# A change to a kernel

A Trainium2 kernel in Tile for eight cores. Each change is traced through the code before it is run; then its result is given, and at the end why.

## The inputs

From the reference program:

~~~python
D_MODEL = 1024
BATCH = 1
SEQ = 512
DEPTH = 1
D_MIX = D_MODEL
MLSTM_WIDTH = D_MIX // 2
N_MLSTM_HEADS = 4
HEAD_DIM = MLSTM_WIDTH // N_MLSTM_HEADS
POOL_WIDTH = D_MIX - MLSTM_WIDTH
POOL_WINDOWS = (2, 4, 8, 16)
N_POOL_GROUPS = len(POOL_WINDOWS)
POOL_GROUP_DIM = POOL_WIDTH // N_POOL_GROUPS
CONV_WIDTH = 4
CHUNK = 64
D_FF = 2816
EPS = 1e-6
OFF_QK = 0
OFF_V = 2 * MLSTM_WIDTH
OFF_O = 3 * MLSTM_WIDTH
OFF_G = 4 * MLSTM_WIDTH
OFF_P = OFF_G + 2 * N_MLSTM_HEADS
D_IN_PROJ = OFF_P + POOL_WIDTH
kernel_name = "hymba_mlstm_pool_macaron"
_drawn_inputs = setup_float32
def setup_float32(seed: int = 0) -> dict:
    key = jax.random.key(0)
    ks = jax.random.split(key, 24)
    nrm = lambda k, shape, scale: jax.random.normal(k, shape, jnp.float32) * scale
    gain = lambda k, shape: 1.0 + 0.1 * jax.random.normal(k, shape, jnp.float32)
    col_scale = jnp.ones((D_IN_PROJ,), jnp.float32).at[OFF_G:OFF_P].set(0.1)
    w_in = nrm(ks[5], (DEPTH, D_MODEL, D_IN_PROJ), D_MODEL ** -0.5) * col_scale
    b_i = nrm(ks[6], (DEPTH, N_MLSTM_HEADS), 0.1)
    b_f = jnp.linspace(3.0, 6.0, N_MLSTM_HEADS, dtype=jnp.float32)[None, :] + nrm(ks[7], (DEPTH, N_MLSTM_HEADS), 0.1)
    return {
        "x": nrm(ks[0], (BATCH, SEQ, D_MODEL), 1.0),
        "ffn1_norm": gain(ks[1], (DEPTH, D_MODEL)),
        "ffn1_w_gate": nrm(ks[2], (DEPTH, D_MODEL, D_FF), D_MODEL ** -0.5),
        "ffn1_w_up": nrm(ks[3], (DEPTH, D_MODEL, D_FF), D_MODEL ** -0.5),
        "ffn1_w_down": nrm(ks[4], (DEPTH, D_FF, D_MODEL), D_FF ** -0.5),
        "mix_norm": gain(ks[8], (DEPTH, D_MODEL)),
        "w_in": w_in,
        "b_gates": jnp.concatenate([b_i, b_f], axis=-1),
        "conv_w": nrm(ks[9], (DEPTH, CONV_WIDTH, 2 * MLSTM_WIDTH), CONV_WIDTH ** -0.5),
        "conv_b": nrm(ks[10], (DEPTH, 2 * MLSTM_WIDTH), 0.01),
        "mh_norm": gain(ks[11], (DEPTH, MLSTM_WIDTH)),
        "pool_w": nrm(ks[12], (DEPTH, N_POOL_GROUPS, POOL_GROUP_DIM, POOL_GROUP_DIM), POOL_GROUP_DIM ** -0.5),
        "pool_scale": gain(ks[13], (DEPTH, POOL_WIDTH)),
        "w_out": nrm(ks[14], (DEPTH, D_MIX, D_MODEL), D_MIX ** -0.5),
        "ffn2_norm": gain(ks[15], (DEPTH, D_MODEL)),
        "ffn2_w_gate": nrm(ks[16], (DEPTH, D_MODEL, D_FF), D_MODEL ** -0.5),
        "ffn2_w_up": nrm(ks[17], (DEPTH, D_MODEL, D_FF), D_MODEL ** -0.5),
        "ffn2_w_down": nrm(ks[18], (DEPTH, D_FF, D_MODEL), D_FF ** -0.5),
        "final_norm": gain(ks[19], (D_MODEL,)),
    }
def setup_float32(seed=0):
    import zlib
    import numpy as np
    out = dict(_drawn_inputs(seed))
    spreads = {}
    factors = {'conv_b': 24.57}
    for name, (base, spread) in spreads.items():
        noise = np.random.default_rng([zlib.crc32(name.encode()), seed]).standard_normal(out[name].shape)
        drawn = base * np.exp(spread * noise) if base else spread * noise
        out[name] = __import__('jax').numpy.asarray(drawn.astype(out[name].dtype))
    for name, factor in factors.items():
        out[name] = (out[name] * factor).astype(out[name].dtype)
    return out
def setup_inputs():
    return {k: jnp.asarray(v).astype(jnp.bfloat16) for k, v in setup_float32(0).items()}
~~~

## The kernel

This version passes the check below. Parts that the changes do not touch are left out, as marked.

~~~python
import contextlib
import ml_dtypes
import numpy as np
import concourse.bass as bass
from concourse import mybir
BF = mybir.dt.bfloat16
F32 = mybir.dt.float32
ALU = mybir.AluOpType
ACT = mybir.ActivationFunctionType
AX = mybir.AxisListType
ALL = ("core_a", "core_b", "hbm")
HEAD = ("core_a", "core_b")
EPS = 1e-6
PAD = 16
HT = 256
W = PAD + HT
MS = [128, 128, 96]
CLAMP = -40.0
def input_shard_spec():
    return {
        "mix_norm": (None, ALL),
        "ffn2_norm": (None, ALL),
# ... lines 23 to 57 left out
    grp = (s // 4 == t // 4).astype(np.float32) / 1024.0
    sel16 = np.zeros((128, 4, 64), np.float32)
    for h in range(4):
        for r in range(8):
            for q in range(16):
                sel16[r * 16 + q, h, q * 4 + h] = 0.5
    return ident, mask, band, tri, sel.reshape(128, 1024), grp, sel16.reshape(128, 256)
def kernel(tc, ins, outs):
    nc = tc.nc
    out = outs[0]
    bf = ml_dtypes.bfloat16
    ident_np, mask_np, band_np, tri_np, sel_np, grp_np, sel16_np = _tables()
    t_ident = nc.inline_tensor(ident_np.astype(bf), name="t_ident")
    t_sel = nc.inline_tensor(sel_np.astype(bf), name="t_sel")
    t_sel16 = nc.inline_tensor(sel16_np.astype(bf), name="t_sel16")
    t_grp = nc.inline_tensor(grp_np, name="t_grp")
    t_mask = nc.inline_tensor(mask_np.astype(bf), name="t_mask")
    t_tri = nc.inline_tensor(tri_np.astype(bf), name="t_tri")
    t_bown = nc.inline_tensor(np.ascontiguousarray(band_np[:, :, 16:, :].transpose(0, 2, 1, 3)).reshape(8, 128, 256).astype(bf), name="t_bown")
    t_half = nc.inline_tensor((np.arange(8, dtype=np.int32) % 2 * 128).reshape(8, 1), name="t_half")
    hist_np = np.zeros((8, 128, 256), np.float32)
    hist_np[:, :16] = band_np[:, :, :16, :].transpose(0, 2, 1, 3).reshape(8, 16, 256)
    t_bhist = nc.inline_tensor(hist_np.astype(bf), name="t_bhist")
    ET = mybir.EngineType
    with contextlib.ExitStack() as es:
        es.enter_context(tc.manual_schedule(engines={ET.PE, ET.Activation, ET.DVE, ET.Pool, ET.SP}))
        const = es.enter_context(tc.sbuf_pool(name="const", bufs=1))
        wts = es.enter_context(tc.sbuf_pool(name="wts", bufs=1))
        comm = es.enter_context(tc.sbuf_pool(name="comm", bufs=1))
        work = es.enter_context(tc.sbuf_pool(name="work", bufs=2))
        ps = es.enter_context(tc.psum_pool(name="ps", bufs=1))
        def ctile(name, shape, dt=F32):
            return const.tile(shape, dt, name=name)
        def halves(name, shape, dt=BF, pool=comm):
            return [pool.tile(shape, dt, name=f"{name}{i}") for i in range(2)]
        def mm_tile(name, shape, dt=F32):
            return ps.tile(shape, dt, name=name, tag="mm", bufs=4)
        def acc_tile(name, shape, dt=F32):
            return ps.tile(shape, dt, name=name, tag="acc", bufs=2)
        def sm_tile(name, shape, dt=F32):
            return ps.tile(shape, dt, name=name, tag="sm", bufs=2)
        pay1 = halves("pay1", [128, W])
        rcv1 = halves("rcv1", [128, 8, W])
        pay2 = halves("pay2", [128, HT])
        rcv2 = halves("rcv2", [128, 8, HT])
        sts1 = halves("sts1", [1, W])
        str1 = halves("str1", [128, W])
        sts2 = halves("sts2", [1, HT])
        str2 = halves("str2", [128, HT])
        ys = halves("ys", [128, 8, HT])
        yr = halves("yr", [128, 8, HT])
        hps_ = halves("hps", [128, 128])
        hpr = halves("hpr", [128, 8, 128])
        hms_ = halves("hms", [128, 128])
        hmr = halves("hmr", [128, 8, 128])
        x2s = halves("x2s", [128, HT])
        x2r = comm.tile([128, 8, 32], BF, name="x2r")
        zs = [[ys[p][:, j * 4:(j + 1) * 4, :].rearrange("p a f -> p (a f)") for j in range(2)] for p in range(2)]
        zr = [[comm.tile([128, 1024], BF, name=f"zr{p}{j}") for j in range(2 - p)] for p in range(2)]
        zh = halves("zh", [128, 512])
        fs = comm.tile([128, 256], BF, name="fs")
        fr = comm.tile([128, 8, 256], BF, name="fr")
        fs16 = halves("fsq", [64, 256])
        fr16 = halves("frq", [64, 8, 256])
        def rng(v, hi):
            return nc.s_assert_within(v, 0, hi, skip_runtime_bounds_check_because="the core index is in range(8)")
        def kp(ap):
            return ap.rearrange("(k p) d -> p k d", p=128)
        def wtile(name, shape):
            return wts.tile(shape, BF, name=name)
        identb = ctile("identb", [128, 128], BF)
        vecg = ctile("vecg", [128, 128], BF)
        vecs = ctile("vecs", [128, 128], BF)
        warm = ctile("warm", [128, 128], BF)
        nc.vector.memset(warm[:], 0.0)
        nc.vector.memset(vecg[:], 0.0)
        nc.gpsimd.memset(vecs[:], 0.0)
        xt_tok = [ctile(f"xtok{j}", [128, 1024], BF) for j in range(4)]
        wg1, wu1 = wtile("wg1", [128, 8, 352]), wtile("wu1", [128, 8, 352])
        wg2, wu2 = wtile("wg2", [128, 8, 352]), wtile("wu2", [128, 8, 352])
        wd1, wd2 = wtile("wd1", [128, 3, 1024]), wtile("wd2", [128, 3, 1024])
# ... lines 139 to 143 left out
        def load_down(t, src):
            return [nc.sync.dma_start(out=t[:, 0:2, :], in_=src[0, 0:256, :].rearrange("(k p) d -> p k d", p=128)),
                    nc.sync.dma_start(out=t[0:96, 2, :], in_=src[0, 256:352, :])]
# ... lines 147 to 164 left out
        nc.sync.dma_start(out=vecs[19:20, :], in_=ins["ffn2_norm"][:])
        ghalf = ctile("ghalf", [1, 1], mybir.dt.int32)
        nc.sync.dma_start(out=ghalf[:], in_=t_half[bass.ds(pid, 1), :])
        xsl = ctile("xsl", [128, 4, 128], BF)
# ... lines 169 to 176 left out
        onesb = ctile("onesb", [128, 128], BF)
        first = ctile("first", [128, 1])
        meanb = ctile("meanb", [128, 128], BF)
        nc.gpsimd.memset(meanb[:], 2.0 ** -10)
# ... lines 181 to 183 left out
        floor = ctile("floor", [128, HT])
        nc.vector.memset(c40[:], -CLAMP)
        nc.vector.memset(floor[:], -3e38)
        nc.gpsimd.memset(onesb[:], 1.0)
        nc.gpsimd.memset(first[:], 0.0)
        nc.gpsimd.memset(first[0:1, :], 1.0)
        for t in (*str1, *str2):
            nc.gpsimd.memset(t[:], 0.0)
# ... lines 192 to 202 left out
        def bcast(o, i, **kw):
            sem = next(sem_iter)
            inc = cc.remote_dma_broadcast_einops(o, i, remote_sem=sem, **kw)
            cc.wait_inc(sem, inc, acquire=[o])
            return cc.last_trigger
        SYNC = mybir.DependencyInfo(mybir.DependencyClass.Sync, mybir.DependencyReason.DATA)
        def after(dmas, trig):
            for d in dmas:
                tc.add_manual_dep(d.ins, trig.ins.name, SYNC, reason="dma turn")
        def warmup(n):
            wps = acc_tile("warm_ps", [128, 512])
            for i in range(n):
                nc.tensor.matmul(wps[:].rearrange("p (a f) -> p a f", a=4), lhsT=warm[:], rhs=warm[:].unsqueeze(1).to_broadcast([128, 4, 128]), start=(i == 0), stop=(i == n - 1))
        def rsqrt_act(dst, src, tmp):
            nc.scalar.activation(tmp, src, ACT.Ln, bias=epst[0:src.shape[0], :])
            nc.scalar.activation(dst, tmp, ACT.Exp, scale=-0.5)
        nc.scalar.preload_act_table_set("natural_log_exp_and_others")
# ... lines 220 to 227 left out
        CSP = 544
# ... lines 229 to 231 left out
        def norm_sq(p, b, act=True, dve=True):
            j = p * 2 + b
            if b == 0 and xss2[p] is None:
                xss2[p] = work.tile([128, 2], F32, name="xss2")
            sq = ys[b][:, p * 4:p * 4 + 4, :].rearrange("p a f -> p (a f)")
            if act:
                nc.scalar.activation(sq[:, 0:CSP], xt_tok[j][:, 0:CSP], ACT.Square, scale=2.0 ** -5, accum_out=xss[:, j:j + 1])
            if dve:
                nc.vector.scalar_tensor_tensor(sq[:, CSP:1024], xt_tok[j][:, CSP:1024], 2.0 ** -10, xt_tok[j][:, CSP:1024], ALU.mult, ALU.mult,
                                               accum_out=xss2[p][:, b:b + 1])
        def norm_hl(p, eng=nc.vector):
            cols = slice(p * 2, p * 2 + 2)
            eng.tensor_tensor(xss[:, cols], xss[:, cols], xss2[p][:], ALU.add)
            hl = xhl[p] = work.tile([128, 2, 2], BF, name="xhl")
            eng.tensor_copy(hl[:, :, 0], xss[:, cols])
            eng.tensor_tensor(hl[:, :, 1], xss[:, cols], hl[:, :, 0], ALU.subtract)
        xrb = [None, None]
        def norm_rb(p, mm=None):
            if mm is not False:
                rp = xrb[p] = acc_tile("rb_ps", [128, HT])
                for b in range(2):
                    for q in range(2):
                        nc.tensor.matmul(rp[:, b * 128:(b + 1) * 128], lhsT=xhl[p][:, b, q:q + 1].to_broadcast([128, 128]), rhs=identb[:],
                                         start=(b == 0 and q == 0), stop=(b == 1 and q == 1), skip_group_check=True)
            if mm is not True:
                rsqrt_act(rb1[p][:], xrb[p][:], work.tile([128, HT], F32, name="rb_ln", bufs=1)[:])
        def transpose_x(p, ks, mk=mm_tile):
            t = mk("xt_ps", [128, len(ks), HT], BF)
            for i, k in enumerate(ks):
                for b in range(2):
                    nc.tensor.transpose(t[:, i, b * 128:(b + 1) * 128], xt_tok[p * 2 + b][:, k * 128:(k + 1) * 128], identb)
            return t
        def transpose_ev(p, ks, t, dve):
            for i, k in enumerate(ks):
                if k in dve:
                    nc.vector.tensor_scalar(hT1[p][:, k, :], t[:, i, :], g1[:, k:k + 1], None, ALU.mult)
                else:
                    nc.scalar.mul(hT1[p][:, k, :], t[:, i, :], g1[:, k:k + 1])
# ... lines 270 to 273 left out
        def proj_mm(dst, w, m, src, ks=range(8)):
            n = MS[m]
            for k in ks:
                nc.tensor.matmul(dst[0:n, :], lhsT=w[:, k, m * 128:m * 128 + n], rhs=src[:, k, :],
                                 start=(k == 0), stop=(k == 7))
        def glu_gate_dve(st, rb=None, twice=False):
# ... lines 280 to 282 left out
            c = work.tile([128, HT], F32, name="glu_c", bufs=3)
            cr = c
            if rb is None:
                nc.vector.tensor_scalar_max(c[0:n, :], pair[0:n, 0, :], CLAMP)
            else:
                cr = work.tile([128, HT], F32, name="glu_cr", bufs=3)
                nc.vector.tensor_tensor(cr[0:n, :], pair[0:n, 0, :], rb[0:n, :], ALU.mult)
                nc.vector.tensor_scalar_max(c[0:n, :], cr[0:n, :], CLAMP)
                if twice:
                    nc.gpsimd.tensor_tensor(cr[0:n, :], c[0:n, :], rb[0:n, :], ALU.mult)
                else:
                    cr = c
            st[1].append([c, cr, None, None])
        def glu_act(st, m, i):
            n = MS[m]
            c = st[1][m][0]
            if i == 0:
                e = st[1][m][3] = work.tile([128, HT], F32, name="glu_e", bufs=3)
# ... lines 301 to 305 left out
            else:
                g = st[1][m][2] = work.tile([128, HT], F32, name="glu_s", bufs=3)
                nc.scalar.activation(g[0:n, :], e[0:n, :], ACT.Exp, scale=-1.0)
        def glu_gate_act(st, m):
            for i in range(3):
                glu_act(st, m, i)
        def glu_w(st, m):
            n = MS[m]
            _, cr, g, _ = st[1][m]
            nc.vector.tensor_tensor(g[0:n, :], cr[0:n, :], g[0:n, :], ALU.mult)
        def up_part(pair, m, cg, act, perm):
            n = MS[m]
            w = cg[2]
            if perm:
                v = "p (S j q) -> p S j q"
                nc.vector.tensor_tensor(
                    act[0:n, m, :].rearrange("p (j S q) -> p S j q", S=8, j=2),
                    pair[0:n, 1, :].rearrange(v, S=8, j=2), w[0:n, :].rearrange(v, S=8, j=2), ALU.mult)
            else:
                nc.vector.tensor_tensor(act[0:n, m, :], pair[0:n, 1, :], w[0:n, :], ALU.mult)
        def glu_gate_mm(st, w, src):
            m = len(st[0])
            pair = mm_tile("gu_ps", [128, 2, HT])
            proj_mm(pair[:, 0, :], w, m, src)
            st[0].append(pair)
        def glu_gate_ew(st, rb=None, twice=False):
            m = len(st[1])
            glu_gate_dve(st, rb, twice)
            glu_gate_act(st, m)
            if m:
                glu_w(st, m - 1)
        def glu_gate(st, w, src, rb=None, twice=False):
            glu_gate_mm(st, w, src)
            glu_gate_ew(st, rb, twice)
        def glu_up(m, st, w, src, act, perm=False, mid=None, at=4):
            if mid is None:
                proj_mm(st[0][m][:, 1, :], w, m, src)
            else:
                proj_mm(st[0][m][:, 1, :], w, m, src, range(at))
                mid()
                proj_mm(st[0][m][:, 1, :], w, m, src, range(at, 8))
            up_part(st[0][m], m, st[1][m], act, perm)
            if m == 0:
                glu_w(st, 2)
        def down1_mm(p, pr):
            tiles = [mm_tile("y_ps", [128, 2, HT]) for _ in range(2)]
            for ks in ((0, 1), (2,)):
                for i in range(2):
                    for h in range(2):
                        m = pr * 4 + i * 2 + h
                        for k in ks:
                            n = MS[k]
                            nc.tensor.matmul(tiles[i][:, h, :], lhsT=wd1[0:n, k, m * 128:(m + 1) * 128], rhs=act1[p][0:n, k, :],
                                             start=(h == 0 and k == 0), stop=(k == 2), skip_group_check=True)
            return tiles
        def down1_ev(p, pr, i, tiles):
            dst = ys[p][:, pr * 4 + i * 2:pr * 4 + i * 2 + 2, :]
            if i == 0:
                nc.scalar.copy(dst, tiles[i][:])
                return None
            return nc.vector.tensor_copy(dst, tiles[i][:])
        def down1_send(p):
            bcast(yr[p][:], ys[p][:], rearrange="R p S f -> S p R f")
# ... lines 369 to 371 left out
        groups = ((0, 1), (2, 3), (4, 5), (6,), (7,))
        xts = [(acc_tile if ks[0] == 7 else mm_tile)("xt_ps", [128, len(ks), HT], BF) for ks in groups]
        vg_ps = sm_tile("vg_ps", [128, 128], BF)
        for b in range(2):
            for ks, t in zip(groups, xts):
# ... lines 377 to 380 left out
        nc.vector.tensor_copy(g1[:], vg_ps[:, 0:32])
        norm_rb(0, mm=True)
        for ks, t in zip(groups, xts):
            transpose_ev(0, ks, t, (0, 1, 4, 5, 6, 7))
        norm_rb(0, mm=False)
        sa = ([mm_tile("gu_ps", [128, 2, HT]) for _ in range(3)], [])
        for m, lo in ((0, 0), (1, 0), (0, 4), (2, 0), (1, 4), (2, 4)):
            proj_mm(sa[0][m][:, 0, :], wg1, m, hT1[0], range(lo, lo + 4))
        for m in range(3):
            glu_gate_dve(sa, rb1[0], True)
        for m, i in ((0, 0), (0, 1), (1, 0), (0, 2), (1, 1), (2, 0), (1, 2), (2, 1), (2, 2)):
            glu_act(sa, m, i)
# ... lines 393 to 417 left out
        norm_rb(1)
        vt_ps = sm_tile("vt_ps", [128, 128], BF)
        nc.tensor.transpose(vt_ps[:], vecs[:], identb)
        vec = ctile("vec", [128, 32])
        nc.vector.tensor_copy(vec[:], vt_ps[:, 0:32])
        bq, bk = vec[:, 8:9], vec[:, 9:10]
        gm, g2 = vec[:, 18:19], vec[:, 19:20]
        dconv = ctile("dconv", [128, 8, 128], BF)
        def conv_diag(lo):
            for i in range(lo, lo + 4):
                nc.gpsimd.tensor_scalar(dconv[:, i, :], identb[:], vec[:, i:i + 1], 1.0, ALU.mult, ALU.mult)
        conv_diag(4)
        nc.vector.tensor_scalar_mul(halfb[:], identb[:], 0.5)
# ... lines 431 to 440 left out
        def prep():
            dyn["r"] = nc.vector.snap(rng(dv_pid, 7) * 128)
            nc.vector.tensor_scalar_add(bqk[:], vec[:, 8:10], -CLAMP)
            nc.vector.tensor_copy(bsel[:].unsqueeze(2), bg[:].rearrange("p (a h) -> p a h", a=2)[:, :, bass.ds(dv_h, 1)])
            nc.vector.tensor_scalar_add(bfc[:], bsel[:, 1:2], -CLAMP)
            for a in range(2):
                nc.vector.tensor_copy(wsel[:, :, a:a + 1], wgt[:, :, bass.ds(dv_h + 4 * a, 1)])
        after([nc.sync.dma_start(out=wv[:], in_=kp(win[:, bass.ds(hoff + 1024, 128)]))], trig_a)
# ... lines 449 to 451 left out
        nc.scalar.mul(xTg[:], xs_ps[:], gm)
        x1 = halves("x1", [128, HT], F32, pool=const)
        x1g = halves("x1g", [128, HT], F32, pool=const)
        def stat_sq(src):
            sq = work.tile([128, HT], BF, name="sq", bufs=1)
            nc.scalar.activation(sq[:], src, ACT.Square)
            return sq
        def stat_send(sq, sts, strv, off=0):
            sp = sm_tile("ssq_ps", [128, HT])
            nc.tensor.matmul(sp[:], lhsT=onesb[:], rhs=sq[:], start=True, stop=True)
            t = nc.scalar.copy(sts[:, off:off + HT], sp[0:1, :])
            bcast(strv[0:8, :], sts[:], repeat="R p f -> S (R p) f")
            return t
        trigs = []
        def reduce1(p):
            rp = acc_tile("red_ps", [128, HT])
            for r in range(8):
                nc.tensor.matmul(rp[:], lhsT=halfb[:], rhs=yr[p][:, r, :], start=(r == 0), stop=(r == 7))
            cols = slice(p * HT, (p + 1) * HT)
            if p == 1:
                nc.vector.tensor_copy(pay1[1][:, 0:PAD], pay1[0][:, HT:W])
            t = nc.vector.scalar_tensor_tensor(pay1[p][:, PAD:W], rp[:], gm, xTg[:, cols], ALU.mult, ALU.add)
            bcast(rcv1[p][:], pay1[p][:], repeat="R p f -> S p R f")
            if p == 0:
                t = reduce1_x(p, rp)
            return t, rp
        def reduce1_x(p, rp):
            return nc.vector.tensor_tensor(x1[p][:], rp[:], xT[:, p * HT:(p + 1) * HT], ALU.add)
        for m in range(3):
            glu_gate_mm(sb_, wg1, hT1[1])
            glu_gate_dve(sb_, rb1[1], True)
            if m < 2:
                glu_gate_act(sb_, m)
        reduce1(0)
        sq0 = stat_sq(x1[0][:])
        glu_gate_act(sb_, 2)
        glu_w(sb_, 0)
# ... lines 489 to 496 left out
        after([nc.sync.dma_start(out=wop[:, :, 0:128], in_=kp(win[:, bass.ds(hoff + 1536, 128)]))], trigs[0])
# ... lines 498 to 520 left out
        H = [{}, {}]
        def stats(strv, rb_dst, rt_dst, off=0):
            rp = acc_tile("rb_ps", [128, HT + 4])
            if off:
                nc.tensor.matmul(rp[:, 0:HT], lhsT=meanb[:], rhs=strv[:, off:off + HT], start=True, stop=True)
            else:
                nc.tensor.matmul(rp[:, 0:HT].rearrange("p (S j q) -> p S j q", S=8, j=2), lhsT=meanb[:],
                                 rhs=strv[:].rearrange("r (j S q) -> r S j q", S=8, j=2), start=True, stop=True)
            if off:
                views = [strv[:, PAD:PAD + 128], strv[:, PAD + 128:W], strv[:, bass.ds(pe_g + PAD, 128)], strv[:, bass.ds(pe_g, 128)]]
            else:
                views = [strv[:, 0:128], strv[:, 128:HT]]
            n = len(views)
            for b in range(n):
                nc.tensor.matmul(rp[:, HT + b:HT + b + 1], lhsT=views[b], rhs=meanb[:, 0:1], start=True, stop=True)
            if off:
                rsqrt_act(rt_dst, rp[:, HT:HT + n], work.tile([128, 4], F32, name="rt_ln")[:, 0:n])
            ln = H[0]["ln"] = work.tile([128, HT], F32, name="rb_ln", bufs=1)
            nc.scalar.activation(ln[:], rp[:, 0:HT], ACT.Ln, bias=epst[:])
            if not off:
                H[0]["rp"] = rp
                stats_rb(rb_dst)
        def stats_rt(rt_dst):
            rsqrt_act(rt_dst, H[0]["rp"][:, HT:HT + 2], work.tile([128, 4], F32, name="rt_ln")[:, 0:2])
        def stats_rb(rb_dst):
            nc.scalar.activation(rb_dst, H[0]["ln"][:], ACT.Exp, scale=-0.5)
        def wk1(name, shape, dt=F32):
            return work.tile(shape, dt, name=name, bufs=1)
        def a_g(p):
            g = H[p]["g"] = sm_tile("g_ps", [128, 2, 2])
            for b in range(2):
                for k in range(8):
                    nc.tensor.matmul(g[:, b, :], lhsT=rcv1[p][:, k, PAD + b * 128:PAD + (b + 1) * 128], rhs=wsel[:, k, :],
                                     start=(k == 0), stop=(k == 7))
        def a_gate1(p):
            d = H[p]
            rt = rtk[p][:, 0:2].unsqueeze(2)
            z, zi, c, m0, l = [d.setdefault(n, wk1("g" + n, [128, 2])) for n in ("z", "zi", "c", "m0", "l")]
            hl = d["hl"] = wk1("ghl", [128, 2, 4], BF)
            nc.vector.tensor_tensor(z[:].unsqueeze(2), d["g"][:, :, 1:2], rt, ALU.mult)
            nc.vector.tensor_tensor(zi[:].unsqueeze(2), d["g"][:, :, 0:1], rt, ALU.mult)
            nc.vector.tensor_scalar(c[:], z[:], bsel[:, 1:2], CLAMP, ALU.add, ALU.max)
            nc.scalar.activation(c[:], c[:], ACT.Exp, scale=-1.0)
            stats_rb(rbm[p][:, PAD:W])
            nc.scalar.activation(l[:], c[:], ACT.Ln, bias=1.0)
        def a_gate1b(p):
            d = H[p]
            z, zi, m0, hl = d["z"], d["zi"], d["m0"], d["hl"]
            nc.vector.tensor_scalar(zi[:], zi[:], bsel[:, 0:1], None, ALU.add)
            nc.vector.tensor_scalar(m0[:], z[:], bfc[:], 0.0, ALU.add, ALU.min)
            nc.vector.tensor_copy(hl[:, :, 2:3], zi[:].unsqueeze(2))
            nc.vector.tensor_tensor(hl[:, :, 3:4], zi[:].unsqueeze(2), hl[:, :, 2:3], ALU.subtract)
        def a_gate2(p, st):
            d = H[p]
            hl = d["hl"]
            if st == 0:
                nc.vector.tensor_tensor(d["l"][:], d["l"][:], d["m0"][:], ALU.subtract)
            elif st == 1:
                nc.vector.tensor_copy(hl[:, :, 0:1], d["l"][:].unsqueeze(2))
            else:
                nc.vector.tensor_tensor(hl[:, :, 1:2], d["l"][:].unsqueeze(2), hl[:, :, 0:1], ALU.subtract)
        def a_erep(p):
            d = H[p]
            hl = d["hl"]
            e = d["e"] = mm_tile("e_ps", [128, HT])
            first = True
            for b in range(2):
                for q in range(4):
                    lh = hl[:, b, q:q + 1].to_broadcast([128, 128])
                    if q >= 2:
                        o, r = e[:, b * 128:(b + 1) * 128], identb[:]
                    elif b == 0:
                        o, r = e[:], trib[:]
                    else:
                        o, r = e[:, 128:HT], trib[:, 0:128]
                    nc.tensor.matmul(o, lhsT=lh, rhs=r, start=first, stop=(b == 1 and q == 3), skip_group_check=True)
                    first = False
            n = d["n"] = sm_tile("n_ps", [128, 3])
            for b in range(2):
                for q in range(2):
                    nc.tensor.matmul(n[:, b:b + 1], lhsT=trib[:, 0:128], rhs=hl[:, b, q:q + 1], start=(q == 0), stop=(b == 0 and q == 1))
                    if b == 1:
                        nc.tensor.matmul(n[:, 1:2], lhsT=onesb[:], rhs=hl[:, 0, q:q + 1], start=False, stop=(q == 1))
            if p == 0:
                for b in range(2):
                    for q in range(2):
                        nc.tensor.matmul(n[:, 2:3], lhsT=onesb[:], rhs=hl[:, b, q:q + 1], start=(b == 0 and q == 0), stop=(b == 1 and q == 1))
        def a_ncol(p):
            d = H[p]
            nf = d["nf"] = work.tile([128, 3], F32, name="nf", bufs=2)
            w = 3 if p == 0 else 2
            nc.vector.tensor_copy(nf[:, 0:w], d["n"][:, 0:w])
            nc.vector.tensor_tensor(ecol[p][:, 2 * p:2 * p + 2], nf[:, 0:2], d["zi"][:], ALU.add)
            if p == 1:
                nc.vector.tensor_scalar(ecol[1][:, 0:2], ecol[0][:], H[0]["nf"][:, 2:3], None, ALU.subtract)
        def a_M(p):
            init = 0.0
            if p == 1:
                mi = wk1("minit", [128, 1])
                nc.vector.tensor_scalar(mi[:], Mr[0][:, HT - 1:HT], H[0]["nf"][:, 2:3], None, ALU.subtract)
                init = mi[:]
            nc.vector.tensor_tensor_scan(Mr[p][:], H[p]["e"][:], floor[:], init, ALU.max, ALU.max)
        def a_k(p, ks=range(8)):
            if ks[0] == 0:
                H[p]["k"] = mm_tile("k_ps", [128, HT])
            kk = H[p]["k"]
            for k in ks:
                nc.tensor.matmul(kk[:], lhsT=wk[:, k, :], rhs=rcv1[p][:, k, PAD:W], start=(k == 0), stop=(k == 7))
        def a_q(p):
            qq = H[p]["q"] = mm_tile("q_ps", [128, 132])
            for k in range(8):
                nc.tensor.matmul(qq[:], lhsT=wq[:, k, :], rhs=rcv1[p][:, k, bass.ds(pe_g + 12, 132)], start=(k == 0), stop=(k == 7))
        def a_uk(p):
            if p == 1:
                nc.vector.tensor_copy(rbm[1][:, 0:PAD], rbm[0][:, HT:W])
                nc.vector.tensor_copy(uk[1][:, 1:4], uk[0][:, HT + 1:HT + 4])
            return nc.vector.tensor_tensor(uk[p][:, 4:4 + HT], H[p]["k"][:], rbm[p][:, PAD:W], ALU.mult)
        def a_uq(p):
            uq = H[p]["uq"] = wk1("uq", [128, 132], BF)
            nc.vector.tensor_tensor(uq[:], H[p]["q"][:], rbm[p][:, bass.ds(dv_g + 12, 132)], ALU.mult)
        def a_v(p):
            vp = H[p]["vp"] = mm_tile("v_ps", [128, 2, 128])
            for b in range(2):
                for k in range(8):
                    nc.tensor.matmul(vp[:, b, :], lhsT=rcv1[p][:, k, PAD + b * 128:PAD + (b + 1) * 128], rhs=wv[:, k, :],
                                     start=(k == 0), stop=(k == 7))
        def a_vx(p):
            for b in range(2):
                nc.vector.tensor_scalar(vx[:, p * 2 + b, 0:128], H[p]["vp"][:, b, :], rtk[p][:, b:b + 1], None, ALU.mult)
        def a_ou(p):
            R = rcv1[p]
            ou = H[p]["ou"] = acc_tile("ou_ps", [128, 256])
            for k in range(8):
                nc.tensor.matmul(ou[:], lhsT=R[:, k, bass.ds(pe_g + PAD, 128)], rhs=wop[:, k, :], start=(k == 0), stop=(k == 7))
        def a_uh(p):
            R = rcv1[p]
            uh = H[p]["uh"] = sm_tile("uh_ps", [128, 128])
            for k in range(8):
                nc.tensor.matmul(uh[:], lhsT=R[:, k, bass.ds(pe_g, 128)], rhs=wop[:, k, 128:256], start=(k == 0), stop=(k == 7))
        def a_og(p, st):
            og = H[p].setdefault("og", None) or H[p].update(og=wk1("og", [128, 128])) or H[p]["og"]
            if st == 0:
                nc.scalar.activation(og[:], H[p]["ou"][:, 0:128], ACT.Relu, scale=rtk[p][:, 2:3], bias=c40[:])
            elif st == 1:
                nc.scalar.activation(og[:], og[:], ACT.Exp, scale=-1.0, bias=c40[:])
            elif st == 2:
                nc.scalar.activation(og[:], og[:], ACT.Ln, bias=1.0)
            else:
                nc.scalar.activation(og[:], og[:], ACT.Exp, scale=-1.0)
        def a_pu(p):
            uo = H[p]["uo"] = wk1("uo", [128, 128], BF)
            nc.scalar.mul(uo[:], H[p]["ou"][:, 128:256], rtk[p][:, 2:3])
        def a_puh(p):
            uh = H[p]["uhs"] = wk1("uhs", [128, 128], BF)
            nc.scalar.mul(uh[:], H[p]["uh"][:], rtk[p][:, 3:4])
        def a_pool1(p):
            pp = sm_tile("pool_ps", [128, 128])
            nc.tensor.matmul(pp[:], lhsT=H[p]["uo"][:], rhs=bown[:, p * 128:(p + 1) * 128], start=True, stop=False)
            nc.tensor.matmul(pp[:], lhsT=H[p]["uhs"][:], rhs=bhist[:, p * 128:(p + 1) * 128], start=False, stop=True)
            H[p]["pp"] = pp
        def a_pl(p):
            pl = H[p]["pl"] = wk1("pl", [128, 128], BF)
            nc.scalar.copy(pl[:], H[p]["pp"][:])
        def a_pool2(p):
            pp = sm_tile("pool_ps", [128, 128])
            nc.tensor.matmul(pp[:], lhsT=wpool[:], rhs=H[p]["pl"][:], start=True, stop=True)
            H[p]["pp2"] = pp
        def a_hp(p):
            t = nc.scalar.copy(hps_[p][:], H[p]["pp2"][:])
            bcast(hpr[p][:], hps_[p][:], repeat="R p f -> S p R f")
            return t
        def a_cv_mm(p, part):
            if part == 0:
                cv = H[p]["cvk"] = mm_tile("cvk_ps", [128, HT])
                for t in range(4):
                    nc.tensor.matmul(cv[:], lhsT=dconv[:, 4 + t, :], rhs=uk[p][:, 1 + t:1 + t + HT], start=(t == 0), stop=(t == 3))
            else:
                cv = H[p]["cvq"] = mm_tile("cvq_ps", [128, 128])
                uq = H[p]["uq"]
                for t in range(4):
                    nc.tensor.matmul(cv[:], lhsT=dconv[:, t, :], rhs=uq[:, 1 + t:1 + t + 128], start=(t == 0), stop=(t == 3))
# ... lines 702 to 716 left out
                nc.scalar.activation(xe, xe, ACT.Exp, scale=-1.0)
        def a_kT(p, part):
            cv, xe = H[p]["cvq" if part else "cvk"], H[p]["xe"]
            cols = slice(HT, 384) if part else slice(0, HT)
            nc.vector.scalar_tensor_tensor(kT[p][:, cols], cv[:], bq if part else bk, xe[:, cols], ALU.add, ALU.mult)
        def a_tm(p):
            tm = H[p]["tm"] = wk1("tm", [128, 4, 128])
            Mo = Mr[p][:, bass.ds(dv_g, 128)]
            for s in range(2 + 2 * p):
                e = ecol[p][:, s:s + 1]
                if s < 2 * p:
                    nc.vector.tensor_scalar(tm[:, s, :], Mo, -1.0, e, ALU.mult, ALU.add)
                else:
                    nc.vector.scalar_tensor_tensor(tm[:, s, :], maskb[:, s - 2 * p, :], e, Mo, ALU.add, ALU.subtract)
        def a_wx(p):
            n = 2 + 2 * p
            wx = H[p]["wx"] = wk1("wx", [128, 4, 128], BF)
            nc.scalar.activation(wx[:, 0:n, :], H[p]["tm"][:, 0:n, :], ACT.Exp)
        def a_S(p):
            ns = 2 + 2 * p
            S = H[p]["S"] = acc_tile("s_ps", [128, 4, 128])
            for s in range(ns):
                nc.tensor.matmul(S[:, s, :], lhsT=kT[s // 2][:, (s % 2) * 128:(s % 2 + 1) * 128], rhs=kT[p][:, HT:384],
                                 start=True, stop=True)
        def a_P(p):
            ns = 2 + 2 * p
            P = H[p]["P"] = wk1("P", [128, 4, 128], BF)
            nc.vector.scalar_tensor_tensor(P[:, 0:ns, :], H[p]["S"][:, 0:ns, :], 128.0 ** -0.5, H[p]["wx"][:, 0:ns, :],
                                           ALU.mult, ALU.mult)
        def a_num(p):
            ns = 2 + 2 * p
            num = H[p]["num"] = acc_tile("num_ps", [128, 129])
            for s in range(ns):
                nc.tensor.matmul(num[:], lhsT=H[p]["P"][:, s, :], rhs=vx[:, s, :], start=(s == 0), stop=(s == ns - 1))
        def a_ms(p):
            ms = H[p]["ms"] = wk1("ms", [128, 128])
            nc.vector.tensor_copy(ms[:], Mr[p][:, bass.ds(dv_g, 128)])
            no = H[p]["no"] = wk1("no", [128, 1])
            nc.vector.tensor_copy(no[:], H[p]["nf"][:, bass.ds(dv_g1, 1)])
        def a_den(p):
            mc = sm_tile("mc_ps", [128, 1])
            nc.tensor.matmul(mc[:], lhsT=H[p]["ms"][:], rhs=first[:], start=True, stop=True)
            cm = H[p]["cm"] = work.tile([128, 1], F32, name="cm")
            nc.vector.tensor_scalar(cm[:], mc[:], H[p]["no"][:], CLAMP, ALU.subtract, ALU.max)
        def a_em(p):
            cm = H[p]["cm"]
            em = H[p]["em"] = work.tile([128, 1], F32, name="em")
            nc.scalar.activation(em[:], cm[:], ACT.Exp, scale=-2.0)
        def a_norm(p):
            d = H[p]
            num = d["num"]
            ssn = d["ssn"] = work.tile([128, 2], F32, name="ssn")
            sqj = wk1("sqj", [128, 128], BF)
            nc.scalar.activation(ssn[:, 1:2], num[:, 128:129], ACT.Square)
            nc.scalar.activation(sqj[:], num[:, 0:128], ACT.Square, scale=128.0 ** -0.5, accum_out=ssn[:, 0:1])
        def a_emx(p):
            em = H[p]["em"]
            nc.vector.tensor_scalar(em[:], H[p]["ssn"][:, 1:2], em[:], EPS, ALU.max, ALU.mult)
        def a_norm2(p, st=None):
            d = H[p]
            if st != 1:
                d["hln"] = work.tile([128, 1], F32, name="hln")
                nc.scalar.activation(d["hln"][:], d["ssn"][:, 0:1], ACT.Ln, bias=d["em"][:])
            if st != 0:
                d["rs"] = work.tile([128, 1], F32, name="hrs")
                nc.scalar.activation(d["rs"][:], d["hln"][:], ACT.Exp, scale=-0.5)
        def a_hms(p):
            nc.vector.tensor_copy(hms_[p][:], H[p]["ht"][:])
            bcast(hmr[p][:], hms_[p][:], repeat="R p f -> S p R f")
        def a_hm(p, st=None):
            d = H[p]
            if st != 1:
                d["hm"] = work.tile([128, 128], BF, name="hm")
                nc.vector.scalar_tensor_tensor(d["hm"][:], d["num"][:, 0:128], d["rs"][:], d["og"][:], ALU.mult, ALU.mult)
            if st != 0:
                ht = d["ht"] = sm_tile("hm_ps", [128, 128], BF)
                nc.tensor.transpose(ht[:], d["hm"][:], identb)
        def out_proj(p):
            xo = acc_tile("xo_ps", [128, HT])
            for i in range(8):
                src, h = (hpr[p], i) if i < 4 else (hmr[p], i - 4)
                kt = h + 4 if i < 4 else h
                nc.tensor.matmul(xo[:], lhsT=wouts[:, kt, :], rhs=src[:, 2 * h:2 * h + 2, :], start=(i == 0), stop=(i == 7))
            t = nc.vector.scalar_tensor_tensor(pay2[p][:], xo[:], g2, x1g[p][:], ALU.mult, ALU.add)
            bcast(rcv2[p][:], pay2[p][:], repeat="R p f -> S p R f")
            v = "d (S j q) -> d S j q"
            nc.vector.tensor_tensor(x2s[p][:].rearrange("d (j S q) -> d S j q", S=8, j=2), xo[:].rearrange(v, S=8, j=2),
                                    x1[p][:].rearrange(v, S=8, j=2), ALU.add)
            return t
        def out_sq(p):
            H[p]["sq2"] = stat_sq(x2s[p][:])
        def out_stat(p):
            stat_send(H[p]["sq2"], sts2[p], str2[p])
            if p == 1:
                bcast(x2r[:].rearrange("d R (j q) -> d R j q", j=2), x2s[1][:].rearrange("d (j f) -> d j f", j=2), rearrange="R d j (S q) -> S d R j q")
        def mix_gates(p, mid=None):
            a_gate1(p)
            if mid is not None:
                mid()
            a_gate1b(p)
            trigs.append(a_uk(p))
            a_gate2(p, 0)
            a_gate2(p, 1)
            a_gate2(p, 2)
            a_uq(p)
        def mix_front(p):
            a_cv_mm(p, 0)
            a_cv_act(p, 0, 0)
            a_cv_mm(p, 1)
            a_cv_act(p, 0, 1)
            a_cv_act(p, 1, 0)
            a_erep(p)
            a_cv_act(p, 0, 2)
            a_cv_act(p, 1, 1)
        def mix_mid(p):
            a_M(p)
            a_cv_act(p, 0, 3)
            a_cv_act(p, 1, 2)
            a_ncol(p)
            a_cv_act(p, 1, 3)
            a_kT(p, 0)
            a_tm(p)
            a_kT(p, 1)
            a_ms(p)
        a_g(0)
        stats(str1[0], rbm[0][:, PAD:W], rtk[0][:], PAD)
        a_gate1(0)
        a_gate1b(0)
        ty = down1_mm(1, 0)
        down1_ev(1, 0, 0, ty)
        down1_ev(1, 0, 1, ty)
        for st in range(3):
            a_gate2(0, st)
        ty = down1_mm(1, 1)
        down1_ev(1, 1, 0, ty)
        trig_b = down1_ev(1, 1, 1, ty)
        down1_send(1)
        after([nc.sync.dma_start(out=wg2[:], in_=kp(ins["ffn2_w_gate"][0]))], trig_b)
        a_k(0)
        a_uk(0)
        a_q(0)
        a_uq(0)
        nc.gpsimd.tensor_tensor(wouts[:], wout[:], vec[:, 10:18].unsqueeze(2).to_broadcast([128, 8, 128]), ALU.mult)
        a_cv_mm(0, 0)
        a_cv_act(0, 0, 0)
        a_erep(0)
        a_cv_mm(0, 1)
        a_cv_act(0, 0, 1)
        a_cv_act(0, 1, 0)
        a_cv_act(0, 0, 2)
        a_cv_act(0, 1, 1)
        a_M(0)
        a_ncol(0)
        a_tm(0)
        a_cv_act(0, 0, 3)
        a_cv_act(0, 1, 2)
        _, red1 = reduce1(1)
        reduce1_x(1, red1)
        a_v(0)
        a_kT(0, 0)
        a_cv_act(0, 1, 3)
        a_kT(0, 1)
        sq1 = stat_sq(x1[1][:])
        a_vx(0)
        a_ms(0)
        nc.vector.tensor_copy(sts1[1][:, 0:PAD], sts1[0][:, HT:W])
        nc.vector.tensor_scalar(x1g[0][:], x1[0][:], g2, None, ALU.mult)
        a_ou(0)
        a_S(0)
        a_wx(0)
        trig_c = stat_send(sq1, sts1[1], str1[1], PAD)
        after([nc.sync.dma_start(out=wu2[:], in_=kp(ins["ffn2_w_up"][0]))], trig_c)
        a_den(0)
        a_P(0)
        a_uh(0)
        a_pu(0)
        a_puh(0)
        a_og(0, 0)
        a_em(0)
        a_pool1(0)
        a_og(0, 1)
        a_num(0)
        a_pl(0)
        a_norm(0)
        a_og(0, 2)
        a_emx(0)
        a_pool2(0)
        a_norm2(0, 0)
        a_og(0, 3)
        a_norm2(0, 1)
        a_hp(0)
        a_g(1)
        stats(str1[1], rbm[1][:, PAD:W], rtk[1][:], PAD)
        a_k(1, range(4))
        a_hm(0)
        a_k(1, range(4, 8))
        a_q(1)
        mix_gates(1, mid=lambda: a_hms(0))
        after(load_down(wd2, ins["ffn2_w_down"])[:1], trigs[-1])
        a_v(1)
        nc.vector.tensor_scalar(x1g[1][:], x1[1][:], g2, None, ALU.mult)
        a_vx(1)
        a_cv_mm(1, 0)
        a_cv_act(1, 0, 0)
        a_cv_mm(1, 1)
        a_cv_act(1, 0, 1)
        a_cv_act(1, 1, 0)
        trig_o = out_proj(0)
        a_cv_act(1, 0, 2)
        a_cv_act(1, 1, 1)
        a_erep(1)
        a_cv_act(1, 0, 3)
        a_cv_act(1, 1, 2)
        a_M(1)
        out_sq(0)
        a_cv_act(1, 1, 3)
        a_ncol(1)
        a_kT(1, 0)
        a_kT(1, 1)
        a_tm(1)
        a_ms(1)
        a_ou(1)
        out_stat(0)
        a_uh(1)
        a_og(1, 0)
        a_pu(1)
        a_puh(1)
        a_og(1, 1)
        a_wx(1)
        selb = ctile("selb", [128, 8, 128], BF)
        after([nc.sync.dma_start(out=selb[:], in_=t_sel[:].rearrange("p (a f) -> p a f", a=8))], trig_o)
        grp = ctile("grp", [128, 128])
        nc.sync.dma_start(out=grp[:], in_=t_grp[:])
        gfin = ctile("gfin", [128, 256], BF)
# ... lines 951 to 953 left out
        def x2_tok(p):
            t = H[p]["x2t"] = sm_tile("x2t_ps", [128, 2, 128], BF)
            for j in range(2):
                nc.tensor.transpose(t[:, j, :], x2s[p][:, j * 128:(j + 1) * 128], identb)
        def add_x2(p, j):
            d = zs[p][j][:, bass.ds(dyn["r"], 128)]
            nc.vector.scalar_tensor_tensor(d, H[p]["x2t"][:, j, :], 2.0, d, ALU.mult, ALU.add)
        def ffn2_down(p, mid=None):
            for j in range(2 - p):
                tiles = [mm_tile("y2_ps", [128, 512]) for _ in range(2)]
                for ks in ((0, 1), (2,)):
                    for h in range(2):
# ... lines 966 to 969 left out
                nc.scalar.mul(zs[p][j][:, 0:512], tiles[0][:], rt2[p][:, j:j + 1])
                last = nc.vector.tensor_scalar(zs[p][j][:, 512:1024], tiles[1][:], rt2[p][:, j:j + 1], None, ALU.mult)
                if p == 0:
                    add_x2(p, j)
# ... lines 974 to 977 left out
        def ffn2_down_last():
            for q in range(4):
                t = mm_tile("y2_ps", [128, 256])
                for k in range(3):
                    n = MS[k]
# ... lines 983 to 987 left out
                else:
                    last = nc.vector.tensor_scalar(dst, t[:], rt2[1][:, 1:2], None, ALU.mult)
                    bcast(zh[q // 2][:], zs[1][1][:, (q - 1) * 256:(q + 1) * 256], rearrange="R (S q) f -> S (R q) f")
            return last
        def final_mm():
            f = acc_tile("fin_ps", [128, 256])
            for j in range(2):
                for h in range(4):
                    nc.tensor.matmul(f[:], lhsT=selb[:, j * 4 + h, :], rhs=zr[0][j][:, h * 256:(h + 1) * 256],
                                     start=(j == 0 and h == 0), stop=(j == 1 and h == 3))
            return f
        def final_x():
            for j in range(2):
                nc.vector.tensor_copy(
                    xpad[:, j, 4:516].rearrange("p (k t u) -> p k t u", k=8, u=4)[:, :, :, 0], x2r[:, :, j * 16:(j + 1) * 16])
        def final_mm16_x(j):
            f = acc_tile("fin_ps", [64, 256])
            for k in range(8):
                off = 4 + k * 64 - k // 2
                nc.tensor.matmul(f[:, (k % 2) * 128:(k % 2 + 1) * 128], lhsT=xpad[:, j, off:off + 64], rhs=identb[:],
                                 start=(k == 0), stop=False, skip_group_check=True)
            return f
        def final_mm16_z(j, f):
            for h in range(4):
                z = zr[1][0][:, h * 256:(h + 1) * 256] if j == 0 else zh[h // 2][:, (h % 2) * 256:(h % 2 + 1) * 256]
                nc.tensor.matmul(f[:], lhsT=sel16[:, h, :], rhs=z,
                                 start=False, stop=(h == 3), skip_group_check=True)
        def final_sq(f, ss=None):
            n = f.shape[0]
            if ss is None:
                ss = work.tile([128, 1], F32, name="fss")
            fq = work.tile([n, 256], BF, name=f"fq{n}", bufs=1)
            nc.scalar.activation(fq[:], f[:], ACT.Square, accum_out=ss[0:n, :])
            return ss
        def final_sum(ss, n=128):
            sg = sm_tile("fsg_ps", [n, 1])
            nc.tensor.matmul(sg[:], lhsT=grp[:, 0:n], rhs=ss[:], start=True, stop=True)
            return sg
        def final_out(sg, f, s_, r_, mid=None):
            n = f.shape[0]
            rf, ln = [work.tile([n, 1], F32, name=f"f{v}{n}") for v in ("rf", "ln")]
            nc.scalar.activation(ln[:], sg[:], ACT.Ln, bias=epst[0:n, :])
            if mid is not None:
                mid()
            nc.scalar.activation(rf[:], ln[:], ACT.Exp, scale=-0.5)
            nc.vector.scalar_tensor_tensor(s_[:], f[:], rf[:], gfin[0:n, :], ALU.mult, ALU.mult)
            bcast(r_[:], s_[:], repeat="R p f -> S p R f")
        def final_store():
            return [nc.sync.dma_start(
                out=out[0, 0:HT, :].rearrange("(R t) (h f) -> (t h) R f", t=32, h=4), in_=fr[:])]
        def final_store16(j):
            nc.sync.dma_start(
                out=out[0, HT:2 * HT, :].rearrange("(R j t) (h f) -> j (t h) R f", j=2, t=16, h=4)[j], in_=fr16[j][:])
        def ffn2_gate_mm(p, st):
            glu_gate_mm(st, wg2, rcv2[p])
        def ffn2_gate(p, st):
            ffn2_gate_mm(p, st)
            glu_gate_ew(st, rb2[p])
        def ffn2_up(p, m, st):
            glu_up(m, st, wu2, rcv2[p], act2[p], perm=True)
        s2 = ([], [])
        ffn2_gate_mm(0, s2)
        a_S(1)
        a_P(1)
        a_den(1)
        a_pool1(1)
        a_og(1, 2)
        a_pl(1)
        stats(str2[0], rb2[0][:], rt2[0][:])
        ffn2_gate_mm(0, s2)
        a_em(1)
        a_og(1, 3)
        a_num(1)
        a_pool2(1)
        a_norm(1)
        glu_gate_dve(s2, rb2[0])
# ... lines 1064 to 1067 left out
        a_norm2(1, 1)
        a_hp(1)
        glu_act(s2, 0, 2)
        ffn2_gate_mm(0, s2)
# ... lines 1072 to 1085 left out
        for m in range(3):
            if m:
                proj_mm(s2[0][m][:, 1, :], wu2, m, rcv2[0])
            glu_w(s2, m)
            up_part(s2[0][m], m, s2[1][m], act2[0], True)
        out_proj(1)
        out_sq(1)
# ... lines 1093 to 1125 left out
~~~

## The check

Each version is built for the chip and then run in the instruction-level simulator with its race detector on. The run must end, and the outputs must be finite and agree with the reference within bounds. A version can fail by a data race, a semaphore race, a deadlock, NaN or inf, wrong values, a read of memory that it has not written, or a refusal by the build. The simulator fills memory that was never written with NaN and refuses most reads of bytes that still belong to an earlier tile. Tile gives a tile its slot at its first write; tiles of one tag take their slots in the order in which the code first writes them, while other ready work may be reordered; a deadlock over slots is found when the kernel is built.

## Change 1, to the kernel above

~~~diff
--- before.py
+++ after.py
@@ -95,7 +95,7 @@
         def acc_tile(name, shape, dt=F32):
             return ps.tile(shape, dt, name=name, tag="acc", bufs=2)
         def sm_tile(name, shape, dt=F32):
-            return ps.tile(shape, dt, name=name, tag="sm", bufs=2)
+            return ps.tile(shape, dt, name=name, tag="sm", bufs=4)
         pay1 = halves("pay1", [128, W])
         rcv1 = halves("rcv1", [128, 8, W])
         pay2 = halves("pay2", [128, HT])
@@ -886,12 +886,12 @@
         a_wx(0)
         trig_c = stat_send(sq1, sts1[1], str1[1], PAD)
         after([nc.sync.dma_start(out=wu2[:], in_=kp(ins["ffn2_w_up"][0]))], trig_c)
+        a_uh(0)
         a_den(0)
         a_P(0)
-        a_uh(0)
         a_pu(0)
+        a_og(0, 0)
         a_puh(0)
-        a_og(0, 0)
         a_em(0)
         a_pool1(0)
         a_og(0, 1)
~~~

### Trace

1. Hunk 1 alters `sm_tile`: tag "sm" goes from `bufs=2` to `bufs=4` in pool `ps`, a PSUM pool whose other tags are "mm" with `bufs=4` and "acc" with `bufs=2`. Hunk 2 moves `a_uh(0)` ahead of `a_den(0)` and `a_P(0)`, touching sm tiles `uh_ps` and `mc_ps` and the PE order. It also moves `a_og(0, 0)` ahead of `a_puh(0)`, touching the ScalarE order of reads of `ou_ps` and `uh_ps`.

2. PSUM space for hunk 1. The Trainium skill's PSUM page gives 8 banks of 2 KiB per partition, 16 KiB in all. Tile pads each PSUM tile to one bank. Before: mm 4 + acc 2 + sm 2 = 8 banks, exactly 16384 bytes. After: 4 + 2 + 4 = 10 banks, if every slot takes a bank.

3. Could the slots be smaller than a bank, so that 10 fit? Largest mm tile: `mm_tile("gu_ps", [128, 2, HT])` in F32 is 2*256*4 = 2048 bytes. Largest acc tile: `warm_ps` [128, 512] F32 is 2048 bytes; `s_ps` [128, 4, 128] F32 is 2048 too. Thus mm and acc alone take 4*2048 + 2*2048 = 12288 bytes, leaving 4096. Largest sm tile printed: `ssq_ps` [128, HT] F32 = 1024 bytes; `x2t_ps` [128, 2, 128] BF is 512; `vt_ps` [128, 128] BF is 256; `uh_ps` and `pool_ps` are 512. Unpadded, four sm slots would be 4*1024 = 4096 bytes, giving 12288 + 4096 = 16384, which is exactly full.

4. The question is therefore whether sm slots are padded to 2048 bytes. The rule that PSUM tiles are padded to one bank, and that two live tiles never share a bank, settles it: each sm slot is 2048 bytes. The total is 12288 + 8192 = 20480 bytes against 16384, an excess of 4096. Sum 3 holds only without padding, so it does not close the suspicion.

5. Could slots be claimed lazily, so that four sm slots never coexist with four mm and two acc? A tile gets its slot at its first write, but `bufs` slots per tag belong to the pool: the pool is opened once by `tc.psum_pool(name="ps", bufs=1)` through `es.enter_context` and lives for the whole kernel. Without `offset=`, which no tile here uses, tags share only within themselves, so the region of the pool is the sum over tags. Tag-level reservation of ten banks has no place to go. No printed line opens another PSUM pool or closes this one.

6. Hunk 2, the sm order. Before: `ssq_ps` from `stat_send`, `mc_ps`, `uh_ps`, `pool_ps`. After: `ssq_ps`, `uh_ps`, `mc_ps`, `pool_ps`. With two slots as before, `mc_ps` would need `ssq_ps` released, and its reader `nc.scalar.copy(sts[:, off:off + HT], sp[0:1, :])` stands earlier. `pool_ps` would need `uh_ps` or `mc_ps` freed; `a_puh(0)` reads `uh_ps` on ScalarE and the `tensor_scalar` in `a_den` reads `mc_ps` on VectorE, both ahead of `a_pool1(0)`. No cycle arises from the order, with two slots or four.

7. Hunk 2, operands. `a_uh(0)` reads `rcv1[0]` and `wop[:, k, 128:256]`. `a_ou(0)` earlier reads the whole width `wop[:, k, :]`, so these bytes are loaded under the same name. `a_den(0)` reads `H[p]["ms"]` and `H[p]["no"]`, both set by `a_ms(0)` above, and `a_P(0)` reads `S` and `wx`, also set above. `a_num(0)` still follows `a_P(0)`.

8. Hunk 2, ScalarE. `a_og(0, 0)` reads `H[p]["ou"][:, 0:128]` and writes `og`; `a_pu` reads columns 128:256 of the same acc tile, and `a_puh` reads `uh_ps`. None depends on the other. The `og` tile is made at stage 0 and used by stages 1 to 3, all later. The acc tag: `ou_ps`, `s_ps`, then `num_ps`, which needs the slot of `ou_ps` or of `s_ps` freed; both readers of `ou_ps`, `a_pu` and `a_og(0, 0)`, and the reader of `s_ps`, `a_P(0)`, stand before `a_num(0)`. This hunk is sound, and its engine and memory pairings are unchanged.

9. Could the left-out lines change the bank count? `_tables`, `a_cv_act`, `ffn2_down` and the rest hold further uses of these rings at most; they cannot lower the maxima found in the printed mm and acc tiles, nor the declared `bufs`.

10. Weighing: hunk 2 carries no fault in what is printed. Hunk 1 asks for ten banks where the partition has eight, on every schedule and before any instruction runs. The pool allocation is expected to be refused for lack of PSUM space at build. The residual doubt is the packing of step 3, where half-bank sm slots would fit exactly, against the one-bank padding of step 4.

Verdict before the run: the build refuses it (chance of passing: 5 in 100).

### Result

The version was refused by the build.

~~~text
ValueError: Not enough space for pool "ps" with 20 kb per partition, max_allocated=0 in MemoryType.PSUM. There was 8 banks left
Pool allocated at kernel.py:97
~~~

## Trying a fix

Steps 2 and 4 found this. The message's 20 kb is ten padded banks of pool "ps"; 8 banks were left. A repair must remove two. The five `xts` tiles hold four "mm" slots and one "acc", and `rb_ps` takes the other, so "sm" must give way.

~~~diff
--- before.py
+++ after.py
@@ -96,5 +96,5 @@
             return ps.tile(shape, dt, name=name, tag="acc", bufs=2)
         def sm_tile(name, shape, dt=F32):
-            return ps.tile(shape, dt, name=name, tag="sm", bufs=4)
+            return ps.tile(shape, dt, name=name, tag="sm", bufs=2)
         pay1 = halves("pay1", [128, W])
         rcv1 = halves("rcv1", [128, 8, W])
~~~

The pool falls to 4 + 2 + 2 = 8 banks, exactly what is left. The moved calls stay. With two "sm" slots, `ssq_ps`, `uh_ps`, `mc_ps` and `pool_ps` follow each other, and every reader that must free a slot stands before the write that needs it. `num_ps` still follows both readers of `ou_ps`. A small doubt remains that the refusal hid a fault of the new order in left-out lines. Chance of passing: 95 in 100.

The patched version passed the check.

The pass confirms that eight banks fit and that the order of both hunks' remains, with `a_uh(0)` and `a_og(0, 0)` moved, builds and runs clean on two "sm" slots; it was not run on a chip. The patch cures the fault. It gives up the whole of the first hunk, the wider "sm" ring, and keeps the reordering. The doubt about a hidden second fault did not come true. No other place needs mending.

## Why change 1 failed

The deciding rule is the pool's bank sum over all its tags: every slot takes a whole bank, and the Trainium skill's PSUM page gives eight banks of 2 KiB per partition. Before the change, `bufs=2` on "sm" kept pool `ps` at exactly eight, with no bank to spare.

On a chip. The build refuses this version, so no program exists and nothing reaches a chip.

The trace in hindsight. The forecast was right, and step 4 decided it. Step 3's unpadded sum of 16384 is correct arithmetic, and the refusal settles its doubt: the half-bank packing was not used. Step 5's question about lazy slots is settled too, since the pool was refused as a whole with eight banks free. Steps 6 to 8 cleared the reordering, step 6 with two "sm" slots or four. The failing version's run did not test that order, because the build stopped first; the patched version ran it with two slots and passed. Step 9 named left-out lines, but the verdict did not rest on them.

To carry over. When a change raises `bufs` on a tag of a PSUM pool, add the slots of all its tags, each rounded up to whole banks however small its tiles are, and compare the sum with what other open PSUM pools leave of the eight banks of a partition.
